# A change to a kernel

A Trainium2 kernel in Tile. Each change is traced through the code before it is run; then its result is given, and at the end why.

## The inputs

From the reference program:

~~~python
D_MODEL = 1024
BATCH = 1
SEQ = 512
DEPTH = 1
HEAD_DIM_A = 64
WIDTH_A = D_MODEL // 2
N_HEADS_A = WIDTH_A // HEAD_DIM_A
HEAD_DIM_B = 64
WIDTH_B = D_MODEL // 2
N_HEADS_B = WIDTH_B // HEAD_DIM_B
CONV_K = 5
CHUNK = 64
N_DIR = 2
N_GROUPS = 4
EXPERTS_PER_GROUP = 8
N_EXPERTS = N_GROUPS * EXPERTS_PER_GROUP
TOP_K = 2
D_EXPERT = D_MODEL // 4
N_MOD = 6
EPS = 1e-6
NEG_INF = -1e30
SPLIT_WIDTHS = (3 * WIDTH_A, WIDTH_A, 2 * N_DIR * N_HEADS_A,
                2 * WIDTH_B, WIDTH_B, WIDTH_B, 2 * N_DIR * N_HEADS_B, 2 * D_MODEL)
D_IN = sum(SPLIT_WIDTHS)
SPLIT_POINTS = tuple(sum(SPLIT_WIDTHS[: i + 1]) for i in range(len(SPLIT_WIDTHS) - 1))
DEPTH_2 = 2
MLA_HEADS = 4
QK_NOPE_DIM = 128
QK_ROPE_DIM = 64
QK_HEAD_DIM = QK_NOPE_DIM + QK_ROPE_DIM
V_HEAD_DIM = 128
Q_LORA_RANK = 256
KV_LORA_RANK = 128
ROPE_THETA = 10000.0
SB_HEADS = 4
SB_HEAD_DIM = 128
D_FF = 2816
CONV_WIDTH = 3
BLOCK_Q = 128
SUB = 16
N_SUB = BLOCK_Q // SUB
MLA_WIDTH = MLA_HEADS * V_HEAD_DIM
def setup_inputs(seed=0):
    out = dict(first_inputs(seed))
    for name, value in second_inputs(seed + 1).items():
        if name != "x":
            out[name + "_2"] = value
    return out
def setup_inputs(seed=0):
    import zlib
    import numpy as np
    out = dict(_drawn_inputs(seed))
    spreads = {}
    factors = {'ada_b': 5.421,
     'norm_mix_g': 8.0,
     'norm_ffn_g': 5.012,
     'gdn_norm_g': 8.0,
     'mlstm_i_bias': 31.403,
     'mlstm_f_bias': 2.734,
     'mlstm_norm_g': 8.0,
     'final_norm_g': 2.78,
     'g_norm1_2': 8.0,
     'b_in_2': 7.641,
     'g_q_lat_2': 8.0,
     'g_kv_lat_2': 8.0,
     'g_q_head_2': 8.0,
     'g_k_head_2': 8.0,
     'g_norm2_2': 6.512,
     'b_conv_2': 7.055}
    for name, (base, spread) in spreads.items():
        noise = np.random.default_rng([zlib.crc32(name.encode()), seed]).standard_normal(out[name].shape)
        drawn = base * np.exp(spread * noise) if base else spread * noise
        out[name] = __import__('jax').numpy.asarray(drawn.astype(out[name].dtype))
    for name, factor in factors.items():
        out[name] = (out[name] * factor).astype(out[name].dtype)
    return out
~~~

## The kernel

This version passes the check below. Parts that the changes do not touch are left out, as marked.

~~~python
import contextlib
import numpy as np
import concourse.bacc as bacc
import concourse.bass as bass
import concourse.tile as tile
from concourse import mybir
from concourse.bass_utils import run_bass_kernel_spmd
F32 = mybir.dt.float32
F32R = mybir.dt.float32r
BF16 = mybir.dt.bfloat16
I32 = mybir.dt.int32
U32 = mybir.dt.uint32
# ... lines 13 to 17 left out
P = 128
T = 512
D = 1024
KD = 8
EPS = 1e-6
NEG = -1.0e30
NMAIN, NEXT = 16, 16
NSLOT = NMAIN + NEXT
# ... lines 26 to 31 left out
def _consts():
    p = np.arange(P)
    same = (p[:, None] // 64) == (p[None, :] // 64)
    parts = [("ident", np.eye(P))]
    parts.append(("nrev", np.where(p[:, None] > p[None, :], -1.0, 0.0)))
# ... lines 37 to 41 left out
    parts.append(("rot", rot))
# ... lines 43 to 45 left out
    parts.append(("sel", sel.reshape(P, 64)))
    parts.append(("row32", np.broadcast_to((p % 32 == 0)[:, None], (P, P))))
    parts.append(("latn", np.where(p < 32, 1 / 256, 1 / 128)[:, None]))
    parts.append(("causal", np.where(p[None, :] <= p[:, None], 0.0, NEG)))
    inv = 1.0 / (np.float32(10000.0) ** (np.arange(32, dtype=np.float32) * np.float32(2.0 / 64)))
    parts.append(("freq", inv.astype(np.float32)[p % 32][:, None]))
# ... lines 52 to 56 left out
    parts += [
# ... lines 58 to 67 left out
    parts += [
# ... lines 69 to 76 left out
    for name, a in parts:
# ... lines 78 to 145 left out
class Build:
# ... lines 147 to 163 left out
    def mm(self, out, lhsT, rhs, start=True, stop=True):
        return self.nc.tensor.matmul(out, lhsT, rhs, start=start, stop=stop)
# ... lines 166 to 176 left out
    def dma(self, q, out, in_):
        return getattr(self.nc, q).dma_start(out, in_)
# ... lines 179 to 200 left out
    def setup(self, ctx):
        tc, nc = self.tc, self.nc
        self.gp = ctx.enter_context(tc.tile_pool(name="gp", bufs=1))
        self.ps = ctx.enter_context(tc.tile_pool(name="ps", bufs=1, space=PSUM))
        self.dp = ctx.enter_context(tc.tile_pool(name="dp", bufs=1, space=DRAM))
# ... lines 206 to 226 left out
    def pd(self, name="pd"):
        return self.ps.tile([P, T], F32, tag="d", bufs=self.ps_d, name=name)
    def pc(self, name="pc"):
        return self.ps.tile([P, T], F32, tag="c", bufs=self.ps_c, name=name)
# ... lines 231 to 270 left out
    def unit(self, key, sel):
# ... lines 272 to 281 left out
        return (i,) + self.ready.pop(i)
# ... lines 283 to 296 left out
    def _ahead(self, i):
        self._loads()
        while self.nsplit < len(self.order_in) and sum(s[0] != "raw" for _, s in self.order_in[i + 1:self.nsplit + 1]) <= self.w_ahead:
# ... lines 300 to 308 left out
            elif self.last[k] == j:
# ... lines 310 to 337 left out
    def fmu(self, key, sel, act, bank=None):
        ps = self.lead_ps.pop((key, sel), None)
        if ps is None:
            u = self.unit(key, sel)
            ps = (bank or self.pd)()
# ... lines 343 to 355 left out
    def lead_g(self, units, act, last=0):
        us = [self.unit(*u) for u in units]
        yield
        ps = [self.pd() for _ in us]
        nk = us[0][1].shape[1]
        def mm(i, k):
            self.mm3(ps[i], us[i][1][:, k, :], us[i][2][:, k, :], act[0][:, k, :], act[1][:, k, :], k == 0, k == nk - 1)
# ... lines 363 to 377 left out
    def ada(self, w, c, bias, out, groups, eng=None):
        for g in groups:
            ps = self.ps.tile([P, T], F32, tag="a", bufs=self.ps_a, name="pa")
            pend = None
            for j in range(9):
                if j < 8:
# ... lines 384 to 392 left out
                    else:
                        h = KD // 2
                        for k in range(h, KD):
                            self.act(t[:, k, :], t[:, k, :], AF.Copy, scale=c[:, k:k + 1])
# ... lines 397 to 411 left out
    def ada_first(self, w, c, bias, out, pool):
        r = pool.tile([P, KD, 32], F32, name="crep")
        self.nc.vector.tensor_copy(r, c.unsqueeze(2).to_broadcast([P, KD, 32]))
        pcol = self.ps.tile([P, T], F32, tag="a", bufs=self.ps_a, name="pa")
# ... lines 416 to 432 left out
    def rsqrt(self, v):
# ... lines 434 to 436 left out
        self.act(y, t, AF.Exp, scale=-0.5)
# ... lines 438 to 450 left out
    def stats_mm(self, ps, k, sq, w=None, n=KD - 1):
# ... lines 452 to 469 left out
        ps = self.pc("pn")
# ... lines 471 to 486 left out
        ps = self.pc(name)
# ... lines 488 to 490 left out
    def modulate(self, xs, rb, A, B, hi, lo, pool):
        nc = self.nc
        pend = None
        for k in range(KD + 1):
            if k < KD:
                t = pool.tile([P, T], F32, tag="md", bufs=4, name="md")
                self.tt(t, xs[k], rb, OP.mult)
                self.act(hi[:, k, :], t, AF.Identity, scale=A[:, k:k + 1], bias=B[:, k:k + 1])
# ... lines 499 to 502 left out
    def proj_norm(self, *args):
        with self.tc.tile_pool(name="pn", bufs=1, reuse_waits="tile") as pool:
            yield from self.proj_norm_in(pool, *args)
    def proj_norm_in(self, pool, units, act, x, gt, A, B, nxt):
# ... lines 507 to 511 left out
        st, pend = self.pc("pst"), None
# ... lines 513 to 519 left out
        pd = [self.pd() for _ in us]
        def mm(ps, u, a, c, ks):
            for k in ks:
                self.mm3(ps[:, c], u[1][:, k, :], u[2][:, k, :], a[0][:, k, c], a[1][:, k, c], k == 0, k == nk - 1)
        def resid(i, c):
            m = m0 + i
            self.stt(x[:, m, c], pd[i][:, c], gt[:, m:m + 1], x[:, m, c], OP.mult, OP.add)
# ... lines 527 to 552 left out
        def subs(n):
            while len(wait) > n:
                k, c, t = wait.pop(0)
                self.stt(lo[:, k, c], t, B[:, k:k + 1], hi[:, k, c].bitcast(F32), OP.add, OP.subtract)
        c, d = C
        for i in range(NL):
            mm(pd[i], us[i], act, c, range(nk))
# ... lines 560 to 567 left out
        for i in range(NL):
            mm(pd[i], us[i], act, d, range(nk))
# ... lines 570 to 574 left out
            elif i == 1:
# ... lines 576 to 583 left out
        pv = [self.pd() for _ in vs]
# ... lines 585 to 643 left out
    def tok_major(self, w, n0, evac, dim=KD):
# ... lines 645 to 647 left out
        for t in range(4):
            if t % 2 == 0:
                ps = self.pd(self.nm("tm"))
# ... lines 651 to 666 left out
    def conv5(self, ps, wname, nt, j, out):
        self.act(out, ps, AF.Copy, scale=self.vc(wname, 2 * nt + j))
# ... lines 669 to 672 left out
    def softplus(self, x, out, mx, tag):
# ... lines 674 to 677 left out
        self.act(e, c, AF.Exp, scale=-1.0)
# ... lines 679 to 692 left out
        ps = self.fm(*self.gate_unit, self.h)
# ... lines 694 to 780 left out
    def gdn_pre(self, qk, v, decay=None):
# ... lines 782 to 790 left out
        for j in range(4):
# ... lines 792 to 795 left out
            self.act(r, r, AF.Exp, scale=-0.5)
# ... lines 797 to 820 left out
    def gdn(self, g, mx, qk, v, Y, Tm, z_d, o_d, side=None, decay=None):
# ... lines 822 to 934 left out
        py = self.pc("pY")
# ... lines 936 to 941 left out
        for d in range(2):
            for par in range(2):
# ... lines 944 to 946 left out
                if par:
                    self.act(dst, src, AF.Copy, scale=-1.0)
# ... lines 949 to 1074 left out
        self.act(sq, of, AF.Square, scale=0.125)
# ... lines 1076 to 1090 left out
    def spill_fm(self, w, n0, nm, dram, conv=None, bias=None):
        for m in range(nm):
# ... lines 1093 to 1096 left out
            elif bias is not None:
                self.ts(st, ps, bias[:, m:m + 1], None, OP.add)
            elif m % 2:
# ... lines 1100 to 1114 left out
    def mlstm_gates(self, gp, mp):
# ... lines 1116 to 1169 left out
        for d in range(2):
            self.act(self.em[:, d], pev[:, d, :, 8 * d:8 * d + 8], AF.Exp, scale=-1.0)
# ... lines 1172 to 1184 left out
    def mlstm(self, mp, qk, v_d, o_d, oh, ol):
# ... lines 1186 to 1214 left out
        for i in range(len(steps) + 1):
# ... lines 1216 to 1229 left out
            if i > 0:
                f, a = steps[i - 1]
                r = rowt.pop(i - 1)
                if a == 0:
                    po = [[self.pc("pm") if hh == 0 else self.pd("pm") for _ in range(2)] for hh in range(2)]
# ... lines 1235 to 1240 left out
                if a == 3:
# ... lines 1242 to 1258 left out
                    out = self.mlstm_out(mp, f, hs, o_d, oh, ol)
# ... lines 1260 to 1267 left out
    def mlstm_out(self, mp, f, hs, o_d, oh, ol):
# ... lines 1269 to 1279 left out
        self.act(e, e, AF.Exp, scale=-1.0)
# ... lines 1281 to 1283 left out
        self.act(sq, hs, AF.Square, scale=0.125)
# ... lines 1285 to 1296 left out
        ps = self.pc("pht")
        for n in range(4):
            self.tr(ps[:, n * P:(n + 1) * P], hv[:, n], self.ident)
        self.act(oh[:, f, :], ps, AF.Copy)
        self.tt(ol[:, f, :], ps, oh[:, f, :].bitcast(F32), OP.subtract)
        yield 0.5
    def gate_loads(self, gate_d, c, pool, ahead=3):
        gt = {}
        def get(m):
# ... lines 1306 to 1309 left out
            self.act(gt[m], gt[m], AF.Tanh, scale=0.5)
# ... lines 1311 to 1319 left out
    def branch_a(self, w, act, ya, gate_d, pool, ahead=3):
        get = self.gate_loads(gate_d, 0, pool, ahead)
        for m in range(KD):
# ... lines 1323 to 1325 left out
            ps = self.pd()
# ... lines 1327 to 1330 left out
    def merge(self, w, act, ya, gate_d, dst, pool):
        get = self.gate_loads(gate_d, 1, pool)
        pend = None
        for m in range(KD):
# ... lines 1335 to 1337 left out
            ps = self.pd()
# ... lines 1339 to 1347 left out
    def merge_split(self, y, yh, yl):
        self.act(yh, y, AF.Copy, scale=0.5)
# ... lines 1350 to 1352 left out
        st, pend = self.pc("pst"), None
# ... lines 1354 to 1363 left out
    def route_start(self, xp, pool, xT, sh, sc, wrt):
# ... lines 1365 to 1381 left out
        self.plt = self.ps.tile([P, T], F32, tag="a", bufs=self.ps_a, name="plt")
# ... lines 1383 to 1388 left out
        def ready(k):
# ... lines 1390 to 1392 left out
            self.act(xa, xT[:, k, :], AF.Copy, scale=A[:, k:k + 1])
# ... lines 1394 to 1402 left out
            else:
                lt = pool.tile([36, T], F32, tag="xa", bufs=2, name="lt")
                self.act(lt, self.plt[0:36, :], AF.Copy)
                pl = self.pl = self.pd("plog")
# ... lines 1407 to 1412 left out
    def route(self, rp):
# ... lines 1414 to 1446 left out
        oh = t("oh", 2, 4, 32)
        for c, q in ((0, q1), (1, q2)):
            tt(oh[:, c].rearrange("p n (g e) -> p n g e", g=4), q.unsqueeze(2).to_broadcast([P, 4, 4, 8]), gb, OP.mult)
        tt(os[:, 0:4], oh[:, 0], oh[:, 1], OP.add)
# ... lines 1451 to 1480 left out
        tt(dots[0], oh, rk.unsqueeze(1).to_broadcast([P, 2, 4, 32]), OP.mult)
# ... lines 1482 to 1488 left out
        tt(dots[1], oh, row(L), OP.mult)
# ... lines 1490 to 1507 left out
        self.tab = self.mg.tile([P, 4, NSLOT], F32, name="tab")
# ... lines 1509 to 1513 left out
        ov, nx, st = t("ov", 32), self.mg.tile([P, 32], F32, name="nx"), self.mg.tile([P, 32], F32, name="nst")
# ... lines 1515 to 1526 left out
        tt(dots[0], oh, row(st), OP.mult)
        ts(fl, fl, 999.0, None, OP.add)
        red(cx, dots[0], axis=AX.X, op=OP.add)
        tt(cx, cx, fl, OP.add)
        self.ext_in = st, nx, cx, px
        nf = t("nf", NMAIN)
        ts(nf, cnt[:, 0:NMAIN], 64.0, None, OP.is_gt)
        self.stt(nf, cnt[:, NMAIN:2 * NMAIN], 64.0, nf, OP.is_gt, OP.max)
        self.need = self.mg.tile([P, NMAIN], I32, name="need")
        nc.vector.tensor_copy(self.need, nf)
    def table_rows(self, hc, hv):
        for c, eng in ((0, None), (1, self.nc.gpsimd)):
            s = slice(4 * c, 4 * c + 4)
            sh = [P, 4, 4, hc.shape[2]]
            self.tt(hv[:, s], hc[:, s].unsqueeze(2).to_broadcast(sh), self.vals[:, s].unsqueeze(3).to_broadcast(sh), OP.mult, eng=eng)
    def table(self, hp, hv, cols):
        pt = self.pc("ptab")
        n = 4 * hv.shape[3]
        for i in range(8):
            self.mm(pt[:, 0:n], hp[i // 4][:, i % 4], hv[:, i].rearrange("p a x -> p (a x)"), i == 0, i == 7)
        pv = pt[:, 0:n].rearrange("p (a x) -> p a x", a=4)
        self.ts(self.ids[:, cols], pv[:, 0, :], OOB, None, OP.add)
        self.nc.vector.tensor_copy(self.tab[:, :, cols], pv)
    def route_extra(self, scratch):
        nc = self.nc
        st, nx, cx, px = self.ext_in
        i128 = self.cc("iota128")
        hp = [a.rearrange("p (n x) -> p n x", n=4) for a in scratch[0:2]]
        for c in range(2):
            self.tt(hp[c], i128.unsqueeze(1).to_broadcast([P, 4, P]), px[:, c].unsqueeze(2).to_broadcast([P, 4, P]), OP.is_equal)
        hc = scratch[2][:, 0:8 * NEXT].rearrange("p (i x) -> p i x", i=8)
        hv = scratch[3][:, 0:32 * NEXT].rearrange("p (i a x) -> p i a x", i=8, a=4)
        self.tt(hc, i128[:, 0:NEXT].unsqueeze(1).to_broadcast([P, 8, NEXT]),
                cx.rearrange("p c n -> p (c n)").unsqueeze(2).to_broadcast([P, 8, NEXT]), OP.is_equal)
        self.table_rows(hc, hv)
        self.ext_in = st, nx, hp, hv, scratch
    def route_extra2(self):
        nc = self.nc
        st, nx, hp, hv, scratch = self.ext_in
        i128 = self.cc("iota128")
        self.table(hp, hv, slice(NMAIN, NSLOT))
        st, nx = [v[0:1, :].unsqueeze(1).to_broadcast([1, NEXT, 32]) for v in (st, nx)]
        col = i128[0:1, 0:NEXT].unsqueeze(2).to_broadcast([1, NEXT, 32])
        a, b = [v[0:1, 0:NEXT * 32].rearrange("p (x e) -> p x e", e=32) for v in scratch[0:2]]
        self.tt(a, st, col, OP.is_le)
        self.tt(b, st, nx, OP.add)
        self.tt(b, b, col, OP.is_gt)
        self.tt(a, a, b, OP.mult)
        self.tt(a, a, i128[0:1, 0:32].unsqueeze(1).to_broadcast([1, NEXT, 32]), OP.mult)
        ef = self.mg.tile([1, NEXT + 1], F32, name="xe")
        nc.vector.tensor_reduce(ef[:, 0:NEXT], a, axis=AX.X, op=OP.add)
        nc.vector.tensor_reduce(ef[:, NEXT:], self.ext_in[1][0:1, :], axis=AX.X, op=OP.add)
        self.ext = self.mg.tile([1, NEXT + 1], I32, name="moe_ext")
        nc.vector.tensor_copy(self.ext, ef)
    def gather(self, idx, i):
        x = self.xg[i % len(self.xg)]
        self.nc.gpsimd.indirect_dma_start(out=x, out_offset=None, in_=self.xa_d, in_offset=bass.IndirectOffsetOnAxis(ap=idx, axis=0),
                                          bounds_check=T - 1, oob_is_err=False)
        return x
    def moe_xt(self, mp, x):
        xt = mp.tile([P, KD, P], F32, tag="xt", bufs=2, name="xt")
        xv = x.rearrange("p (q k) -> p k q", k=KD)
        for b in range(2):
            ps = self.pc("pxt")
            for k in range(4):
                self.tr(ps[:, k * P:(k + 1) * P], xv[:, 4 * b + k, :], self.ident)
            self.tt(xt[:, 4 * b:4 * b + 4, :], ps.rearrange("p (k t) -> p k t", k=4),
                    self.b8[:, 4 * b:4 * b + 4].unsqueeze(2).to_broadcast([P, 4, P]), OP.add)
        return xt
    def moe_up(self, ps, xt, gu, k, parts):
        for i, r, n in parts:
            self.mm(ps[i][r:r + n, :], xt[:, k, r:r + n], gu[i][:, :, k, :], k == 0, k == KD - 1)
    def moe_act(self, s, ps, w, rows):
        self.act(s[rows], ps[rows, 0:256], AF.Silu)
        self.stt(s[rows], s[rows], w[rows], ps[rows, 256:512], OP.mult, OP.mult)
    def moe_st(self, mp, ss):
        n = len(ss)
        pt = self.pc("pst")
        for i, s in enumerate(ss):
            sv = s.rearrange("p (q k) -> p k q", k=2)
            for k in range(2):
                self.tr(pt[:, (2 * i + k) * P:(2 * i + k + 1) * P], sv[:, k, :], self.ident)
# ... lines 1609 to 1621 stand in the diff
                    part(k, narrow, False, False)
        part(1, wide, False, True)
        ys = []
        for py in pys:
            yh, yl = [mp.tile([P, T], F32R, tag="y", bufs=4, name=n) for n in ("yh", "yl")]
            self.act(yh, py, AF.Copy)
            self.tt(yl, py, yh.bitcast(F32), OP.subtract)
            ys.append((yh, yl))
        return ys
    def moe_hot(self, tok):
        oh = self.gp.tile([P, T], F32R, tag="sq", bufs=2, name="toh")
        self.ts(oh, self.tokens, tok, None, OP.is_equal)
        return oh
    def moe_back(self, y, oh, h, ks):
        for j in ks:
            k, s = 4 * h + j, slice(j * P, (j + 1) * P)
            ps = self.pc("pb")
            self.mm(ps, y[0][:, s], oh, True, False)
            self.mm(ps, y[1][:, s], oh, False, True)
            x = self.mx[:, k, :]
            self.stt(x, ps, self.mgt[:, k:k + 1], x, OP.mult, OP.add)
    def moe_ring(self, mw, wg, wu, wd, gu_bufs, dn_bufs):
        self.gus, self.dns = {}, {}
        def gu(e, _, eng):
            t = mw.tile([P, 2, KD, 256], F32, tag="gu", bufs=gu_bufs, name="gu")
            self.dma(eng, t[:, 0], wg[e].rearrange("(p k) f -> p k f", k=KD))
            self.dma(eng, t[:, 1], wu[e].rearrange("(p k) f -> p k f", k=KD))
            self.gus[e] = t
        def dn(e, h, eng):
            t = mw.tile([P, 2, T], F32, tag="dn", bufs=dn_bufs, name="dn")
            self.dma(eng, t, wd[e].rearrange("(p k) d -> p k d", k=2)[:, :, h * T:(h + 1) * T])
            self.dns[e, h] = t
        queue, n = [], [0, 0]
        for c in range(NMAIN + 1):
            for f, c_, h in ((gu, c, 0), (dn, c - 1, 0), (dn, c - 1, 1)):
                if 0 <= c_ < NMAIN:
                    for i in range(2):
                        queue.append((f, n[f is dn], c_ + 16 * i, h))
                        n[f is dn] += 1
        def pump(nu, nd, top=99, eng="sync"):
            while queue and top and queue[0][1] < (nd + dn_bufs if queue[0][0] is dn else nu + gu_bufs):
                f, _, e, h = queue.pop(0)
                f(e, h, eng)
                top -= 1
        return pump
    def moe_rows(self, mp):
        nc = self.nc
        self.xg = [mp.tile([P, D], F32, name=f"xg{i}") for i in range(3)]
        for x in self.xg:
            nc.gpsimd.memset(x, 0.0)
        self.sA = [self.gp.tile([P, 256], F32, tag="adacc", bufs=2, name=f"sa{i}") for i in range(2)]
        self.sB = [mp.tile([P, 256], F32, name=f"sb{i}") for i in range(2)]
        for i in range(2):
            nc.gpsimd.memset(self.sA[i][96:128] if i == 0 else self.sA[i][32:64], 0.0)
            nc.gpsimd.memset(self.sB[i][0:32] if i == 0 else self.sB[i][64:96], 0.0)
        self.zero = mp.tile([P, T], BF16, name="zero")
        nc.gpsimd.memset(self.zero, 0.0)
        self.tokens = mp.tile([P, T], F32, name="tokens")
        for i in range(4):
            self.ts(self.tokens[:, i * P:(i + 1) * P], self.cc("iota128"), i * P - OOB, None, OP.add, eng=nc.gpsimd)
    def moe(self, mp, pump, tab_d):
        tab, ids = self.tab, self.ids
        n = NMAIN
        rows = ((slice(0, 64), slice(64, 96)), (slice(32, 64), slice(64, 128))), ((slice(0, 32), slice(64, 128)), (slice(0, 64), slice(96, 128)))
        parts = ((((0, 0, 64), (1, 64, 64)), ((0, 64, 32), (1, 32, 32))), (((1, 0, 64), (0, 64, 64)), ((0, 0, 32), (1, 96, 32))))
        g, xt, ps, s, st, y, oh, need = {}, {}, {}, {}, {}, {}, {}, {}
# ... lines 1688 to 1744 stand in the diff
        ext = self.ext
        n = nc.values_load(ext[0:1, NEXT:NEXT + 1], min_val=0, max_val=NEXT)
        with tc.For_i(0, n, 1) as i:
            e = nc.sync.value_load(ext[0:1, bass.ds(i, 1)], min_val=0, max_val=31)
            gu = mw.tile([P, 2, KD, 256], F32, tag="gu", bufs=gu_bufs, name="gux")
            self.dma("sync", gu[:, 0], wg[bass.ds(e, 1)].rearrange("o (p k) f -> p (o k) f", k=KD))
            self.dma("sync", gu[:, 1], wu[bass.ds(e, 1)].rearrange("o (p k) f -> p (o k) f", k=KD))
            dn = [mw.tile([P, 2, T], F32, tag="dn", bufs=dn_bufs, name="dnx") for _ in range(2)]
            for h in range(2):
                self.dma("sync", dn[h], wd[bass.ds(e, 1)].rearrange("o (p k) d -> p (o k) d", k=2)[:, :, h * T:(h + 1) * T])
            tab = mp.tile([P, 4], F32, tag="tabx", bufs=1, name="tabx")
            self.dma("sync", tab, tab_d[:, :, bass.ds(i + NMAIN, 1)].rearrange("p c o -> p (c o)"))
            ids = mp.tile([P, 1], U32, tag="idsx", bufs=1, name="idsx")
            self.ts(ids, tab[:, 0:1], OOB, None, OP.add)
            w = mp.tile([P, 1], F32, tag="wx", bufs=1, name="wx")
            self.tt(w, tab[:, 1:2], tab[:, 2:3], OP.add)
            x = self.gather(ids, 0)
            self.act(x, x, AF.Copy, scale=tab[:, 3:4])
            xt = self.moe_xt(mp, x)
            ps = self.pd("pgx")
            for k in range(KD):
                self.moe_up([ps], xt, [gu], k, [(0, 0, P)])
            s = self.sA[0]
            self.moe_act(s, ps, w, slice(0, P))
            st = self.moe_st(mp, [s])
            ys = self.moe_down(mp, st, [[d] for d in dn], [(0, 0, P)])
            oh = self.moe_hot(tab[:, 0:1])
            for h in range(2):
                self.moe_back(ys[h], oh, h, range(4))
    def moe_block(self, xT, gt, wg, wu, wd, gu_bufs=6, dn_bufs=8):
        tc = self.tc
        self.mx, self.mgt = xT, gt
        tab_d = self.dp.tile([P, 4, NSLOT], F32, name="tab_d")
        with tc.tile_pool(name="mw", bufs=1, reuse_waits="tile") as mw, tc.tile_pool(name="mg", bufs=1, reuse_waits="tile") as mg:
            pump = self.moe_ring(mw, wg, wu, wd, gu_bufs, dn_bufs)
            pump(0, 0, 7)
            self.mg = mg
            self.moe_rows(mg)
            with tc.tile_pool(name="rp", bufs=1, reuse_waits="tile") as rp:
                self.route(rp)
            with tc.tile_pool(name="mp", bufs=1, reuse_waits="tile") as mp:
                self.moe(mp, pump, tab_d)
                self.moe_extra(mp, mw, wg, wu, wd, tab_d, gu_bufs, dn_bufs)
    def moe_end(self, xT, g, sc, sh):
        tc, nc = self.tc, self.nc
        gf = self.vc("g_fin")
        xs = [xT[:, k, :] for k in range(KD)]
        A = self.gain(g, sc)
        Ag = self.gp.tile([P, KD], F32, name="Ag")
        self.tt(Ag, A, gf, OP.mult)
        g2 = self.gp.tile([P, KD], F32, name="gfin2")
        self.tt(g2, gf, gf, OP.mult)
        w2 = self.gp.tile([P, 1], F32, name="gfin2d")
        self.ts(w2, g2[:, KD - 1:KD], 1.0 / D, None, OP.mult)
        with tc.tile_pool(name="md", bufs=1, reuse_waits="tile") as mc:
            s1, s2 = self.pc("pn"), self.pc("pn")
            sq = []
            for k in range(KD):
                q = mc.tile([P, T], F32, name=f"sqg{k}")
                if k % 2:
                    self.act(q, xs[k], AF.Square)
                else:
                    self.tt(q, xs[k], xs[k], OP.mult)
                sq.append(q)
            self.prime()
            for a, z in ((0, 4), (4, KD - 1)):
                for k in range(a, z):
                    self.stats_mm(s1, k, sq[k])
                for k in range(a, z):
                    self.stats_mm(s2, k, sq[k], g2[:, k:k + 1])
            p2 = self.pc("pn2")
            parts = [self.gp.tile([P, T], F32, tag="sq", bufs=2, name="part") for _ in range(2)]
            nc.vector.tensor_copy(parts[0], s1)
            self.act(parts[1], s2, AF.Copy)
            for i in range(2):
                self.stats_cols(p2, 8 * i, parts[i], sq[KD - 1], w2 if i else None)
            m = self.gp.tile([P, 2, 4], F32, name="m2")
            pv = p2[:, 0:16].rearrange("p (a i n) -> p i a n", a=2, i=2)
            nc.vector.tensor_copy(m, pv[:, 0])
            self.tt(m, m, pv[:, 1], OP.add)
# ... lines 1825 to 1871 left out
    def rms4(self, groups, scale):
        A = self.al
        n = 32 * len(groups)
        ps = self.pc("prr")
# ... lines 1876 to 1880 left out
        self.ts(v, ps[0:n], scale, EPS, OP.mult, OP.add)
        self.act(t, v, AF.Ln)
        self.act(y, t, AF.Exp, scale=-0.5)
# ... lines 1884 to 1891 left out
        ps = self.pc("pr4")
# ... lines 1893 to 1917 left out
    def mla(self, l, o):
# ... lines 1919 to 1924 left out
        with self.tc.tile_pool(name="al", bufs=1, reuse_waits="tile") as self.al:
            yield from self.mla_qkv(l, qn, qr, kn, kp, v)
        with self.tc.tile_pool(name="ae", bufs=1, reuse_waits="tile") as self.al:
# ... lines 1928 to 2018 left out
    def mla_attend(self, qn, qr, kn, kp, v, o):
# ... lines 2020 to 2022 left out
        for h in range(5):
            pp = []
            for n in range(4):
# ... lines 2026 to 2041 left out
                if pend is not None:
                    hp, es = pend
                    if n == 0:
                        po = self.pd("po")
# ... lines 2046 to 2062 left out
        ps = self.pc("prot")
# ... lines 2064 to 2068 left out
    def stick(self, q, k, v, o):
        nc, A = self.nc, self.ap
        pend = None
        for h in range(5):
            zs, ls = [], []
            acc = None
            if h < 4:
                for n in (3, 2, 1, 0):
# ... lines 2077 to 2082 left out
                    self.act(e[:, c:], e[:, c:], AF.Exp, scale=-1.0)
# ... lines 2084 to 2107 left out
            if pend is not None:
                hp, az = pend
                po = self.pd("pso")
# ... lines 2111 to 2116 left out
    def ffn(self, l, xT, gt, yh, yl, pool):
# ... lines 2118 to 2128 left out
        def half(i, which, between):
            j = i + NF * which
            ps = self.fm(*self.half_of(wu, 2816 * which, i), self.h)
            between()
            t = pool.tile([P, T], F32, tag="cv", bufs=4, name="cv")
            self.act(t, ps, AF.Identity, scale=self.vc(wc, 88 + j), bias=self.vc(bc, j))
# ... lines 2135 to 2163 left out
    def attention(self, l, fill_extra=None):
# ... lines 2165 to 2167 left out
        with tc.tile_pool(name="ap", bufs=1, reuse_waits="tile") as ap:
# ... lines 2169 to 2175 left out
            with tc.tile_pool(name="am", bufs=1, reuse_waits="tile") as am:
                self.ap = am
                fill = self.drive(self.mla(l, om), fill)
            with tc.tile_pool(name="as", bufs=1, reuse_waits="tile") as am:
# ... lines 2180 to 2187 left out
    def merged(self, l, gate_d, yh, yl, gt, xd, xT, A, B):
        tc, nc = self.tc, self.nc
        hi, lo = self.h
        with tc.tile_pool(name="my", bufs=1, reuse_waits="tile") as my:
# ... lines 2192 to 2218 left out
    def mixer(self, mod0, mod1, px):
# ... lines 2220 to 2223 left out
        with tc.tile_pool(name="x0", bufs=1, reuse_waits="tile") as x0:
# ... lines 2225 to 2268 left out
        with tc.tile_pool(name="mb", bufs=1, reuse_waits="tile") as mb:
            with tc.tile_pool(name="ms", bufs=1, reuse_waits="tile") as ms:
# ... lines 2271 to 2274 left out
                with tc.tile_pool(name="mq", bufs=1, reuse_waits="tile") as mq:
# ... lines 2276 to 2281 left out
                with tc.tile_pool(name="mx", bufs=1, reuse_waits="tile") as mx:
# ... lines 2283 to 2303 left out
            oh, ol = [ph.enter_context(tc.tile_pool(name=n, bufs=1, side="right", reuse_waits="tile")).tile([P, 4, T], F32R, name=n)
# ... lines 2305 to 2309 left out
            with tc.tile_pool(name="mp", bufs=1, reuse_waits="tile") as mp:
                fill = self.chain(fill, self.branch_in(oa_d, hi, lo), place(), self.branch_a("wa", (hi[:, 0:4], lo[:, 0:4]), ya, mg_d, mp, 2))
                fill = self.drive(self.mlstm(mp, qk, v_d, o_d, oh, ol), fill)
                self.drain(fill)
        with tc.tile_pool(name="mr", bufs=1, reuse_waits="tile") as mr:
            with ph:
# ... lines 2316 to 2321 left out
                self.drain(self.merge("wb", (oh, ol), ya, mg_d, dst, mr))
# ... lines 2323 to 2331 left out
    def run(self, ctx):
# ... lines 2333 to 2356 left out
        for l in range(2):
            mod = mods[1 + l]
            gate_d = self.attention(l, self.ada("ada1", c2, self.vc("ada_b1"), mods[1], (1, 2), self.nc.gpsimd) if l == 0 else None)
            with tc.tile_pool(name="yp", bufs=1, reuse_waits="tile") as yp:
                yh, yl = [yp.tile([P, KD, T], F32R, name=n) for n in ("fyh", "fyl")]
                with tc.tile_pool(name="xq", bufs=1, reuse_waits="tile") as xq:
# ... lines 2363 to 2372 left out
def _build(tc, I, O, order):
    with contextlib.ExitStack() as ctx:
        b = Build(tc, I, O, order)
        b.ps_d, b.ps_c, b.ps_a = 3, 4, 1
# ... lines 2377 to 2420 left out
~~~

## The check

Each version is built for the chip and then run in the instruction-level simulator with its race detector on. The run must end, and the outputs must be finite and agree with the reference within bounds. A version can fail by a data race, a semaphore race, a deadlock, NaN or inf, wrong values, a read of memory that it has not written, or a refusal by the build. The simulator fills memory that was never written with NaN and refuses most reads of bytes that still belong to an earlier tile. Tile gives a tile its slot at its first write; tiles of one tag take their slots in the order in which the code first writes them, while other ready work may be reordered; a deadlock over slots is found when the kernel is built.

## Change 1, to the kernel above

~~~diff
--- before.py
+++ after.py
@@ -1609,13 +1609,15 @@
         st = self.gp.tile([P, T], F32, tag="mt", bufs=2, name="st").rearrange("p (k t) -> p k t", t=P)
         self.nc.vector.tensor_copy(st[:, 0:2 * n], pt[:, 0:2 * n * P].rearrange("p (k t) -> p k t", t=P))
         return st
-    def moe_down(self, mp, st, dn, wide, narrow=(), need=None):
+    def moe_down(self, mp, st, dn, wide, narrow=(), need=None, between=None):
         pys = [self.pc("py") for _ in dn]
         def part(k, parts, start, stop):
             for py, d in zip(pys, dn):
                 for i, r, n in parts:
                     self.mm(py[r:r + n], st[:, 2 * i + k, r:r + n], d[i][:, k, :], start, stop)
         part(0, wide, True, False)
+        if between is not None:
+            between()
         if narrow:
             with self.tc.If(need > 0):
                 for k in range(2):
@@ -1688,57 +1690,59 @@
         def scale(x):
             if x < n:
                 self.act(g[x], g[x], AF.Copy, scale=tab[:, 3, x:x + 1])
-        def start(x):
-            if x == 0:
-                scale(x)
+        def rows_of(x):
             xt[x] = self.moe_xt(mp, g.pop(x))
             if x + 3 < n:
                 g[x + 3] = self.gather(ids[:, x + 3:x + 4], x + 3)
             need[x] = self.nc.tensor.value_load(self.need[0:1, x:x + 1])
+        def banks(x):
             ps[x] = [self.pd("pgA"), self.pd("pgB") if x % 2 == 0 else self.ps.tile([P, T], F32, tag="a", bufs=self.ps_a, name="pgB")]
+            if x < 2:
+                for i, r, m in parts[x][1]:
+                    self.mm(ps[x][i][r:r + m, :], self.zero[:, 0:m], self.zero)
         def narrow(x):
-            with self.tc.If(need[x] > 0) as c:
+            with self.tc.If(need[x] > 0):
                 for k in range(KD):
                     self.moe_up(ps[x], xt[x], gus, k, parts[x % 2][1])
-            with c.Else():
-                for i, r, m in parts[x % 2][1]:
-                    self.mm(ps[x][i][r:r + m, :], self.zero[:, 0:m], self.zero)
         for x in range(3):
             g[x] = self.gather(ids[:, x:x + 1], x)
         pump(0, 0, eng="gpsimd")
-        start(0)
+        scale(0)
+        rows_of(0)
         scale(1)
         for x in range(n + 2):
             gus = [self.gus[x + 16 * i] for i in range(2)] if x < n else None
+            if x < n:
+                banks(x)
             for k in range(KD):
                 if x < n:
                     self.moe_up(ps[x], xt[x], gus, k, parts[x % 2][0])
                 if k == 1 and 0 < x <= n:
                     st[x - 1] = self.moe_st(mp, s.pop(x - 1))
-                for j in ((), range(k - 1, k), range(6, KD))[min(k, 1) + k // 7] if x > 1 else ():
-                    self.moe_back(y[x - 2][j // 4], oh[x - 2], j // 4, (j % 4,))
+                if k == 4 and x + 1 < n:
+                    rows_of(x + 1)
+                    scale(x + 2)
+                    if x == 1:
+                        self.route_extra2()
+                        self.dma("scalar", tab_d, tab)
+                if k in (1, 4) and x > 1:
+                    self.moe_back(y[x - 2][k // 4], oh[x - 2], k // 4, range(4))
+            if 0 < x <= n:
+                c = x - 1
+                y[c] = self.moe_down(mp, st.pop(c), [[self.dns[c + 16 * e, h] for e in range(2)] for h in range(2)],
+                                     *parts[c % 2], need[c], (lambda: narrow(x)) if x < n else None)
+                oh[c] = self.moe_hot(tab[:, 0, c:c + 1])
+            elif x == 0:
+                narrow(0)
             if x < n:
-                narrow(x)
                 i = x % 2
                 s[x] = self.sA[i], self.sB[i]
                 for e in range(2):
                     for r in rows[i][e]:
                         self.moe_act(s[x][e], ps[x][e], tab[:, 1 + e, x:x + 1], r)
                 del ps[x], xt[x]
-            if x + 1 < n:
-                start(x + 1)
-            if x + 2 < n:
-                scale(x + 2)
             if x == 0:
                 self.route_extra([mp.tile([P, T], F32, tag="y", bufs=4, name="xs") for _ in range(4)])
-            if x == 1:
-                self.route_extra2()
-                self.dma("scalar", tab_d, tab)
-            if 0 < x <= n:
-                c = x - 1
-                y[c] = self.moe_down(mp, st.pop(c), [[self.dns[c + 16 * e, h] for e in range(2)] for h in range(2)],
-                                     *parts[c % 2], need[c])
-                oh[c] = self.moe_hot(tab[:, 0, c:c + 1])
             pump(2 * (x + 1), 4 * x)
     def moe_extra(self, mp, mw, wg, wu, wd, tab_d, gu_bufs, dn_bufs):
         nc, tc = self.nc, self.tc
~~~

### Trace

1. The diff, hunk by hunk.
- Hunk 1: `moe_down` gains `between`, called after `part(0, wide, True, False)`. It touches the `py` tiles (tag "c", 4 slots).
- Hunk 2a: `start` splits into `rows_of` (xt, gather, `need`) and `banks` (`ps[x]`, tags "d" with 3 slots and "a" with 1). `banks` zeroes the narrow rows by matmul only for `x < 2`.
- Hunk 2b: `narrow` loses its `Else`, which zeroed the narrow rows on every trip whose `need` was 0.
- Hunk 2c: `rows_of(x+1)`, `scale(x+2)` and `route_extra2` move to k == 4. `moe_back` runs four at a time at k = 1 and k = 4.
- Hunk 2d: `moe_down` and `moe_hot` move above `moe_act`. `narrow(x)` runs inside `moe_down(x-1)`.

2. Rows of each `ps` tile. For even x, the wide parts write pgA 0:64 and pgB 64:128; the narrow parts are pgA 64:96 and pgB 32:64. For odd x, the wide parts write pgB 0:64 and pgA 64:128; the narrow parts are pgA 0:32 and pgB 96:128. `moe_act` reads `rows[i][e]`. For even x these are pgA 0:64, 64:96 and pgB 32:64, 64:128. For odd x they are pgA 0:32, 64:128 and pgB 0:64, 96:128. These reads stand outside any `If`, so the narrow rows are read on every trip.

3. Who writes the narrow rows, under this tile's name, before `moe_act` reads them? `banks(x)` makes fresh tiles each trip: `ps[x] = [self.pd("pgA"), ...]`.
- x = 0: the zero matmul writes pgA 64:96 and pgB 32:64, all 512 columns (`self.zero` is [P, T]). The wide matmul at k == 0 then has start set. The Trainium skill, "PSUM — Partial Sum Buffer", states that a first matmul clears bits, not data, over the quadrants it writes. pgA 0:64 covers quadrants 0 and 1, so the zeros in quadrant 2 stay, and the same holds for pgB. The rows are defined.
- x = 1: `parts[1][1]` zeroes pgA 0:32 and pgB 96:128. Defined likewise.
- x = 2: `if x < 2` is false. The only writer left is `moe_up(..., parts[0][1])` inside `with self.tc.If(need[x] > 0)`, and the `Else` is gone. With `need[2] == 0`, nothing writes pgA 64:96 or pgB 32:64 of the new tiles. Then `self.act(s[rows], ps[rows, 0:256], AF.Silu)` reads them.
- x = 7 and x = 15 behave the same, with pgA 0:32 and pgB 96:128.

4. What those bytes are. Tag "d" has 3 slots. Even trips take two (pgA, pgB) and odd trips take one. After trips 0 and 1, each slot has had just one narrow quadrant zeroed. At x = 2 the tiles reuse slots of earlier tiles. If slots follow the same pattern, pgA(2) sits where pgA(0) sat and pgB(2) where pgB(0) sat. Rows 64:96 and 32:64 then hold either zeros or narrow results written under trip 0's names. Under another slot choice they hold wide results of trip 0 or 1. Either way the last writer of those bytes is an earlier tile. The simulator refuses most reads of bytes that still belong to an earlier tile, this activation's among them, so the slot choice does not matter.

5. Is `need[x] == 0` reached for some x in 2..15? `nf` is `cnt[:, 0:16] > 64` maxed with `cnt[:, 16:32] > 64`. There are 512 tokens × 2 choices = 1024 assignments over 32 experts, a mean of 32. Fifteen counts above 64 would need at least 975 of the 1024. For all 14 trips 2..15 to take the branch, 14 experts would need at least 65 each, 910 assignments in total. The lines forming `cnt` are left out. The factors in the inputs can skew routing, but a spread that even across 14 chosen pairs is very unlikely. Finding: the first trip x ≥ 2 with `need` 0 reads unwritten rows of a fresh PSUM tile.

6. Would the values survive on the chip? The `w` of unused rows comes from `tab`, and `table` fills it by a one-hot matmul, which suggests 0 for empty rows. Stale finite data times 0 gives 0, which appears to be the intent. That argument concerns values; the refusal happens at the read, before the multiply.

7. Tag "d" and "a" slot progress. At x = 2, `banks(2)` needs two "d" slots. pgA(0) and pgB(0) were last read by `moe_act` at the end of trip 0, and only pgA(1) may still be live. That totals three. The "a" tile of trip 3 waits on `moe_act` of trip 1. `moe_act(1)` depends on matmuls of trip 1 that are written earlier, so no cycle forms.

8. Tag "c", 4 slots, trip x = 2.
- k = 1: `pst`, read at once by the `st` copy, then four `pb`, each read by its own `stt`.
- k = 4: two `pxt`, then four `pb`.
- `moe_down`: two `py`, live across `between()`.
`narrow` allocates nothing. Each tile's readers are written directly after its writers, except the two `py`, so at most two are pinned by later code. At x = 1, `ptab` is read within `table`. The pool keeps turning.

9. The `py` accumulation across `narrow(x)`. The inserted matmuls start groups in the `ps[x]` banks. Those are separate live tiles and therefore separate banks, so the written bits of `py` are untouched. Within `ps[x]`, the narrow start clears only its own quadrant, which is disjoint from the wide quadrants listed in step 2. The lambda is called within the same trip, so `x` and `gus` are current. The two `If` blocks follow each other and do not nest.

10. Tag "y", 4 slots. `route_extra` takes four `xs` at the end of trip 0. `moe_down(0)` at trip 1 writes yh and yl after its matmuls. The last readers of `xs` are in `route_extra2`, now at k == 4 of trip 1, which is earlier in the code than `moe_down(0)`. At trip 2, y[0] is fully read at k = 1 and k = 4, before `moe_down(1)` writes four new tiles. For trip 17, y[15] is read with no further writer. This order closes the suspicion.

11. xt, g, sA/sB, oh.
- xt has 2 slots. xt[x+1] is written at k == 4 of trip x, and xt[x-1] had its last reader in `narrow(x-1)` of the trip before.
- `rows_of(x+1)` gathers x+4 into `xg[(x+1) % 3]`, which `moe_xt` has just read; Tile tracks that tile.
- `scale(x+2)` is guarded by `if x < n`. At x = 14 it returns without work, and g[15] was scaled at x = 13.
- oh (2 slots) for c = x-1 is written in trip x, after oh[x-3] was read in trip x-1.
- s[x-1] is read by `moe_st` at k == 1 of trip x, before `moe_act(x)`.
- `need[x]` is loaded in trip x-1 and used by `narrow(x)` and `moe_down(x)`. It lives somewhat longer than before, a small number of registers.

12. Weight ring. `pump(2*(x+1), 4*x)` is unchanged. The `gus` of trip x are last read by `narrow(x)`, still within trip x. The `dns` for c = x-1 are read within trip x before `pump`. The `tab_d` store moves with `route_extra2` and still follows `table`.

13. Weighing. Steps 7 to 12 close without a deadlock, race or build refusal in the printed lines. Steps 3 to 5 show an unconditional read of PSUM rows whose only writer under the new tile is a branch skipped when `need` is 0. That occurs on every schedule once such a trip x ≥ 2 comes. The bytes were written before by earlier tiles, so a refusal of the read is expected ahead of any NaN or wrong value. The forecast is a read of another tile's data, at the `Silu` activation on the narrow rows.

Verdict before the run: it reads memory that it has not written, or goes out of bounds (chance of passing: 14 in 100).

### Result

The version read memory that it had not written, or went out of bounds.

~~~text
RuntimeError: Attempt to read data for psum tensor pgA_6749 (id: 297) accessed memory that's potentially conflicting with
  - pgA_6533 (line 228, 
~~~

## Trying a fix

Steps 3 to 5 found this: pgA_6749 is the fresh pgA, pgA_6533 an earlier pgA, and line 228 is the `return` of `pd`; the message is cut there. `banks` must zero the narrow rows on every trip; its loop also covers pgB, and keeps `narrow` free of an `Else`.

~~~diff
--- before.py
+++ after.py
@@ -1698,7 +1698,6 @@
         def banks(x):
             ps[x] = [self.pd("pgA"), self.pd("pgB") if x % 2 == 0 else self.ps.tile([P, T], F32, tag="a", bufs=self.ps_a, name="pgB")]
-            if x < 2:
-                for i, r, m in parts[x][1]:
-                    self.mm(ps[x][i][r:r + m, :], self.zero[:, 0:m], self.zero)
+            for i, r, m in parts[x % 2][1]:
+                self.mm(ps[x][i][r:r + m, :], self.zero[:, 0:m], self.zero)
         def narrow(x):
             with self.tc.If(need[x] > 0):
~~~

Each fresh pgA and pgB now gets its narrow quadrant written before `moe_act` reads it, whatever `need` is. The wide start touches other quadrants, and a taken `narrow` overwrites the zeros. `x % 2` keeps the index legal for all 16 trips. The patch adds two matmuls a trip in 14 trips and no tile, so slot order stays. The remaining risk is a later fault that the refusal hid, such as a race around the two neighbouring `If` blocks. Chance of passing: 87 in 100.

The patched version passed the check.

The pass shows that zeroing the narrow rows on every trip closes the fault and that no second fault showed; a chip was not tried. The patch cures it, giving up the limit of zeroing to the first two trips: the matmuls run even where `need` is set. "`banks` must zero" is too strong: an `Else` in `narrow`, as before the change, is another place to write these rows.

## Why change 1 failed

The deciding rule is the simulator's: most reads of bytes that still belong to an earlier tile are refused, this activation's among them. Before the change, the `Else` in `narrow` protected these rows. The Trainium skill, "PSUM — Partial Sum Buffer", differs for the chip: bytes a matmul leaves unwritten keep their data and stay readable. Harm there is not settled. With `need` 0, `moe_down` skips its `If(need > 0)`, the only place that reads the columns of `st` for these rows. Stale products that stay finite would therefore not reach the output, whether or not `w` is 0 there. A NaN or inf might spread through the transposes in `moe_st`, whose `tr` is left out.

The trace in hindsight. Steps 3 to 5 decided it; 975 and 910 recount correctly. Step 4 is false in part: "they hold wide results of trip 0 or 1". Trip 1 writes only rows 0:32 and 64:128 of its pgA, so pgB of trip 2 placed in that slot would find rows 32:64 from an older "d" tile. Step 10 is false in "no further writer": `moe_down` in `moe_extra` writes tag "y" again. Step 5 rested on left-out `cnt` lines; the result settles that `need` is 0 on some trip x ≥ 2. Step 6 guessed zero weights from the printed `table`; the routing lines that would settle it are left out. It also missed that zero weights are not needed here: with `need` 0 the skipped `If` in `moe_down` already leaves the narrow rows out. The patched version's pass supports steps 7 to 12, apart from that phrase of step 10, in the simulator only.

To carry over. When a change removes an `Else` or limits a zero-fill to the first trips of a loop, check whether the tile is allocated anew on each trip, and whether every row read outside the branch has a writer under that tile's name when the branch is skipped.
